# A change to a kernel

A Trainium2 kernel in Tile. Each change is traced through the code before it is run; then its result is given, and at the end why.

## The inputs

From the reference program:

~~~python
D_MODEL = 2048
BATCH = 1
SEQ = 256
DEPTH = 2
HEAD_DIM = 64
MIX_WIDTH = D_MODEL
A_WIDTH = MIX_WIDTH // 2
A_HEADS = A_WIDTH // HEAD_DIM
A_KV_HEADS = A_HEADS // 4
WINDOW = 128
B_WIDTH = MIX_WIDTH - A_WIDTH
POOL_WINDOWS = (2, 4, 8, 16)
POOL_GROUPS = len(POOL_WINDOWS)
POOL_GW = B_WIDTH // POOL_GROUPS
C_WIDTH = MIX_WIDTH // 2
C_HEADS = 4
C_DV = C_WIDTH // C_HEADS
C_DQK = C_DV // 2
C_CONV = 4
C_CHUNK = 64
FORGET_BIAS = 3.0
D_WIDTH = MIX_WIDTH - C_WIDTH
D_HEADS = D_WIDTH // HEAD_DIM
D_KV_HEADS = D_HEADS // 4
MOBA_BLOCK = 256
MOBA_TOPK = 3
MOBA_QCHUNK = 32
D_FF = 5632
FFN_CONV = 3
NORM_EPS = 1e-6
NEG_INF = -1e30
EVEN_IN = A_WIDTH + 2 * A_KV_HEADS * HEAD_DIM + B_WIDTH
ODD_IN = 2 * C_HEADS * C_DQK + 2 * C_WIDTH + 2 * C_HEADS + D_WIDTH + 2 * D_KV_HEADS * HEAD_DIM
N_EVEN = (DEPTH + 1) // 2
N_ODD = DEPTH // 2
kernel_name = 'hybrid_swa_pool_mlstm_moba_block'
_drawn_inputs = setup_inputs
def setup_inputs(seed: int = 0) -> dict:
    key = jax.random.key(seed)
    ks = jax.random.split(key, 25)
    D = D_MODEL
    def nrm(k, shape, s):
        return s * jax.random.normal(k, shape, jnp.float32)
    def gain(k, shape):
        return 1.0 + nrm(k, shape, 0.05)
    return {
        'x': nrm(ks[0], (BATCH, SEQ, D), 1.0),
        'c': nrm(ks[1], (BATCH, D), 1.0),
        'ada_w': nrm(ks[2], (DEPTH, D, 6 * D), D ** -0.5),
        'ada_b': nrm(ks[3], (DEPTH, 6 * D), 0.02),
        'norm_mix_pre': gain(ks[4], (DEPTH, D)),
        'norm_mix_post': gain(ks[5], (DEPTH, D)),
        'norm_ffn_pre': gain(ks[6], (DEPTH, D)),
        'norm_ffn_post': gain(ks[7], (DEPTH, D)),
        'ffn_w_up': nrm(ks[8], (DEPTH, D, 2 * D_FF), D ** -0.5),
        'ffn_conv_w': nrm(ks[9], (DEPTH, FFN_CONV, D_FF), FFN_CONV ** -0.5),
        'ffn_conv_b': nrm(ks[10], (DEPTH, D_FF), 0.02),
        'ffn_w_down': nrm(ks[11], (DEPTH, D_FF, D), D_FF ** -0.5),
        'ev_w_in': nrm(ks[12], (N_EVEN, D, EVEN_IN), D ** -0.5),
        'ev_w_out': nrm(ks[13], (N_EVEN, MIX_WIDTH, D), MIX_WIDTH ** -0.5),
        'ev_sinks': nrm(ks[14], (N_EVEN, A_HEADS), 1.0),
        'ev_pool_w': nrm(ks[15], (N_EVEN, POOL_GROUPS, POOL_GW, POOL_GW), POOL_GW ** -0.5),
        'ev_pool_b': nrm(ks[16], (N_EVEN, POOL_GROUPS, POOL_GW), 0.02),
        'ev_pool_scale': gain(ks[17], (N_EVEN, B_WIDTH)),
        'od_w_in': nrm(ks[18], (N_ODD, D, ODD_IN), D ** -0.5),
        'od_w_out': nrm(ks[19], (N_ODD, MIX_WIDTH, D), MIX_WIDTH ** -0.5),
        'od_conv_w': nrm(ks[20], (N_ODD, C_CONV, 2 * C_HEADS * C_DQK), C_CONV ** -0.5),
        'od_conv_b': nrm(ks[21], (N_ODD, 2 * C_HEADS * C_DQK), 0.02),
        'od_gate_b': jnp.concatenate([nrm(ks[22], (N_ODD, C_HEADS), 0.1),
                                      FORGET_BIAS + nrm(ks[23], (N_ODD, C_HEADS), 0.1)], axis=-1),
        'od_mh_norm': gain(ks[24], (N_ODD, C_WIDTH)),
    }
def setup_inputs(seed=0):
    import zlib
    import numpy as np
    out = dict(_drawn_inputs(seed))
    spreads = {}
    factors = {'ffn_conv_b': 6.084, 'ev_pool_b': 5.836, 'od_conv_b': 8.0, 'od_mh_norm': 13.896}
    for name, (base, spread) in spreads.items():
        noise = np.random.default_rng([zlib.crc32(name.encode()), seed]).standard_normal(out[name].shape)
        drawn = base * np.exp(spread * noise) if base else spread * noise
        out[name] = __import__('jax').numpy.asarray(drawn.astype(out[name].dtype))
    for name, factor in factors.items():
        out[name] = (out[name] * factor).astype(out[name].dtype)
    return out
~~~

## The kernel

This version passes the check below. Parts that the changes do not touch are left out, as marked.

~~~python
from contextlib import ExitStack
import numpy as np
import concourse.bass as bass
import concourse.tile as tile
from concourse import mybir
from concourse._compat import with_exitstack
F32 = mybir.dt.float32
F32R = mybir.dt.float32r
AF = mybir.ActivationFunctionType
OP = mybir.AluOpType
AX = mybir.AxisListType
PSUM = bass.MemoryType.PSUM
D = 2048
T = 256
NK = D // 128
FF = 5632
NF = FF // 128
EPS = 1e-6
FAR = -2.6e32
FF_CHUNKS = ((0, 12), (12, 12), (24, 12), (36, 8))
SLOTS = (3, 2)
EARLY = (3, 5, 7, 9, 10)
ATAG = "aw"
GR = 37
N0 = 12
N1 = 24
ADA_0 = 48
ADA_FIRST = 1.0
PACE_0 = (1.5,1.5,1,1,0.5)
ADA_PACE = (0.8, 0.5, 0.3)
SH_M, SC_M, GT_M, SH_F, SC_F, GT_F = range(6)
PE_Q = 0
DVE_ADA = ([(0, s, b) for b in range(4 * PE_Q, NK) for s in (SC_F, SH_F)] + [(0, GT_F, b) for b in range(NK)]
           + [(1, s, b) for s in (SC_M, SH_M, GT_M, SC_F, SH_F, GT_F) for b in range(NK)])
PAIRS = [(8 * t + j, 8 * t + 4 + j) for t in range(2) for j in range(4)]
HEADS = np.array([64 * h + e for pr in PAIRS for h in pr for e in range(64)])
def cols(v):
    return v.reshape(-1, 128).T
def w_tiles(w):
    k, m = w.shape
    return w.reshape(k // 128, 128, m // 128, 128).transpose(2, 1, 0, 3)
def w_halves(w):
    k, m = w.shape
    return w.reshape(2, 8, 128, m // 256, 256).transpose(3, 0, 2, 1, 4).reshape(-1, 128, 8, 256)
def w_quarters(w):
    k, m = w.shape
    w = w.reshape(4, 4, 128, m // 512, 4, 128).transpose(0, 3, 2, 4, 1, 5)
    return w.reshape(4, m // 512, 128, 16, 128)
def w_moving(w):
    k, m = w.shape
    return w.reshape(k // 512, 4, 128, m // 512, 512).transpose(3, 0, 2, 1, 4)
def ada_quarters(sc, sh):
    w = np.stack([sc.reshape(D, 4, 4, 4, 32), sh.reshape(D, 4, 4, 4, 32)], axis=4)
    w = w.transpose(1, 0, 3, 4, 2, 5).reshape(4, 8, 2, 128, 1024)
    return w.transpose(0, 1, 3, 2, 4)
class Smalls:
    def __init__(self):
        self.at, self.n = {}, 0
    def add(self, name, n):
        self.at[name] = (self.n, n)
        self.n += n
SM = Smalls()
# ... lines 63 to 69 left out
SM.add("pool_scale", 8)
SM.add("sinks", 16)
SM.add("od_w", 32)
SM.add("od_b", 8)
SM.add("mh", 8)
SM.add("gate_b", 2)
def lay_out(i):
    f = lambda n: np.asarray(i[n])
    a = {}
    a["x"] = f("x")[0]
    c = f("c")[0]
    a["c_col"] = cols(c)
    a["c_row"] = c[None]
    aw = f("ada_w")
    sec = lambda l, s: aw[l][:, s * D:(s + 1) * D]
    a["ada_m"] = ada_quarters(sec(0, SC_M), sec(0, SH_M))
    a["ada_f"] = ada_quarters(sec(0, SC_F), sec(0, SH_F))
    a["ada_g"] = sec(0, GT_M).reshape(D, NK, 4, 32).transpose(0, 2, 1, 3).reshape(NK, 128, D)
    a["ada_dve"] = np.stack([sec(l, s)[:, 128 * b:128 * b + 128].T for l, s, b in DVE_ADA])
    ev = f("ev_w_in")[0]
    a["ev_first"] = w_quarters(np.concatenate([ev[:, 1024:1280], ev[:, :1024][:, HEADS], ev[:, 1536:1792]], axis=1))
    a["ev_v"] = w_halves(ev[:, 1280:1536])
    a["ev_p"] = w_tiles(ev[:, 1792:])
    wo = f("ev_w_out")[0]
    a["ev_out"] = w_moving(np.concatenate([wo[:1024][HEADS], wo[1024:]]))
    a["pool_w"] = f("ev_pool_w")[0].reshape(4, 2, 128, 256).transpose(2, 0, 1, 3)
    od = f("od_w_in")[0]
    a["od_qk"] = w_tiles(od[:, :1024])
    a["od_v"] = w_halves(od[:, 1024:2048])
    a["od_o"] = w_tiles(od[:, 2048:3072])
    g = od[:, 3072:3080]
    z = np.zeros((D, 28), g.dtype)
    a["od_g"] = np.concatenate([g[:, :4], z, g[:, 4:]], axis=1).reshape(NK, 128, 36).transpose(1, 0, 2)
    q = od[:, 3080:4104][:, HEADS]
    a["od_first"] = w_quarters(np.concatenate([od[:, 4104:4360], q[:, :256]], axis=1))
    a["od_q"] = w_tiles(q[:, 256:])
    a["od_vd"] = w_halves(od[:, 4360:4616])
    wo = f("od_w_out")[0]
    a["od_out"] = w_moving(np.concatenate([wo[1024:][HEADS], wo[:1024]]))
    up, dn = f("ffn_w_up"), f("ffn_w_down")
    for l, n in ((0, N1), (1, 4)):
        pairs = up[l].reshape(D, 2, NF, 128)[:, ::-1, :n // 2].transpose(0, 2, 1, 3).reshape(D, 128 * n)
        a[f"up_first{l}"] = w_quarters(pairs)
    a["up"] = np.stack([w_tiles(up[l]) for l in range(2)])
    a["down"] = np.stack([w_moving(dn[l]) for l in range(2)])
    sm = np.zeros((128, SM.n), np.float32)
    def put(name, v):
        o, n = SM.at[name]
        sm[:, o:o + n] = v
# ... lines 119 to 137 left out
def trunk(ctx: ExitStack, tc: tile.TileContext, A, out):
    nc = tc.nc
    const = ctx.enter_context(tc.tile_pool(name="const", bufs=1))
    wst = ctx.enter_context(tc.tile_pool(name="wst", bufs=4))
    whp = ctx.enter_context(tc.tile_pool(name="whp", bufs=6))
    wlp = ctx.enter_context(tc.tile_pool(name="wlp", bufs=5))
    gr = ctx.enter_context(tc.tile_pool(name="gr", bufs=GR))
    sml = ctx.enter_context(tc.tile_pool(name="sml", bufs=4))
    pp = ctx.enter_context(tc.tile_pool(name="pp", bufs=8, space=PSUM))
    ALL = slice(None)
    def granule(dt=F32, shape=(128, 2, T)):
        return gr.tile(list(shape), dt, name="g", tag="g")
    def half(name, dt=F32):
        return sml.tile([128, T], dt, name=name, tag="t", bufs=4)
    def bank(shape):
        return pp.tile(list(shape), F32, name="ps", tag="ps")
    smalls = const.tile([128, SM.n], F32, name="smalls")
    c_col = const.tile([128, NK], F32, name="c_col")
    c_rep = const.tile([128, NK, 32], F32, name="c_rep")
    c_row = const.tile([128, D], F32, name="c_row")
    X = [const.tile([128, D], F32, name=f"x{t}") for t in range(2)]
    nc.sync.dma_start(c_col, A["c_col"])
    nc.scalar.activation(c_col, c_col, AF.Silu)
    nc.vector.tensor_copy(c_rep, c_col[:, :, None].to_broadcast([128, NK, 32]))
    def x_part(t, c):
        return X[t][:, 512 * c:512 * c + 512]
    def sm(name, j=None, n=1):
        o, w = SM.at[name]
        return smalls[:, o:o + w] if j is None else smalls[:, o + j:o + j + n]
    ones = const.tile([128, 128], F32, name="ones")
    nc.vector.memset(ones, 1.0)
    ones_r = const.tile([128, 128], F32R, name="ones_r")
    nc.vector.tensor_copy(ones_r, ones)
    ident = const.tile([128, 128], F32, name="ident")
    nc.gpsimd.affine_select(ident, ones, pattern=[[-1, 128]], compare_op=OP.is_equal, fill=0.0,
                            base=0, channel_multiplier=1)
    eps = const.tile([128, 1], F32, name="eps")
    nc.vector.memset(eps, EPS)
    dist = const.tile([128, 384], F32, name="dist")
    def distances(windowed):
        for q0, cs in ((0, slice(0, 128)), (128, slice(128, 384))):
            n = cs.stop - cs.start
            d = dist[:, cs]
            nc.gpsimd.iota(d, pattern=[[1, n]], base=-q0, channel_multiplier=-1, allow_small_or_imprecise_dtypes=True)
            nc.gpsimd.affine_select(d, d, pattern=[[-1, n]], compare_op=OP.is_ge, fill=FAR,
                                    base=q0, channel_multiplier=1)
            if windowed and q0:
                nc.gpsimd.affine_select(d, d, pattern=[[1, n]], compare_op=OP.is_gt, fill=FAR,
                                        base=128 - q0, channel_multiplier=-1)
        return dist
    after = const.tile([128, T], F32, name="after")
    nc.gpsimd.memset(after, 0.0)
    nc.gpsimd.affine_select(after, after, pattern=[[1, T]], compare_op=OP.is_ge, fill=-1e32,
                            base=0, channel_multiplier=-1)
    class Behind:
        gen, pace, due, count, fillers = iter(()), 0.0, 0.0, 0, []
        marks, marked = (), 0
        def push(self):
            with ExitStack() as after_norm:
                if self.marked > 0:
                    self.marked -= 1
                    for ins in self.marks:
                        after_norm.enter_context(tc.issue_after(ins))
                next(self.gen, None)
            self.count += 1
        def step(self):
            self.due += self.pace
            while self.due >= 1:
                self.due -= 1
                self.push()
            for f in list(self.fillers):
                if next(f, 1) == 1:
                    self.fillers.remove(f)
        def fill(self, f):
            self.fillers.append(f)
            return f
        def drain(self, *fs):
            for f in fs:
                for _ in f:
                    pass
                if f in self.fillers:
                    self.fillers.remove(f)
        def finish(self):
            for _ in self.gen:
                pass
    behind = Behind()
    def load(src, shape=(128, NK, 128), tag="w"):
        w = wst.tile(list(shape), F32, name="w", tag=tag, bufs=SLOTS[tag == "a"])
        nc.sync.dma_start(w, src)
        return w
    def split(src, hi, lo):
        nc.scalar.activation(hi, src, AF.Copy)
        nc.vector.tensor_tensor(lo, src, hi.bitcast(F32), op=OP.subtract)
    def load_split(src, shape=(128, NK, 128)):
        w = load(src, shape)
        n = shape[1]
        parts = []
        for i in range(2):
            a, b = (n // 2) * i, n if i else n // 2
            hi = whp.tile([128, b - a, shape[2]], F32R, name="whi", tag="whi")
            lo = wlp.tile([128, b - a, shape[2]], F32R, name="wlo", tag="wlo")
            split(w[:, a:b, :], hi, lo)
            parts.append((hi, lo))
        behind.step()
        def at(i):
            hi, lo = parts[i // (n // 2) if i < n else 1]
            i %= n // 2
            return hi[:, i, :], lo[:, i, :]
        return at
    def mm3(ps, lhs, rhs, first, last, **kw):
        (lh, ll), (rh, rl) = lhs, rhs
        nc.tensor.matmul(ps, lh, rh, start=first, stop=False, **kw)
        nc.tensor.matmul(ps, lh, rl, start=False, stop=False, **kw)
        nc.tensor.matmul(ps, ll, rh, start=False, stop=last, **kw)
    def products(srcs, act, nk=NK):
        W = [load_split(s, (128, nk, 128)) for s in srcs]
        PS = [bank((128, T)) for _ in srcs]
        for k in range(nk):
            for w, ps in zip(W, PS):
                mm3(ps, w(k), act(k), k == 0, k == nk - 1)
        return PS
    def first_products(name, norm, between, pre=()):
        groups = A[name].shape[1]
        acc = [bank((128, 2, T)) for _ in range(2 * groups)]
        PS = [acc[m // 2][:, m % 2, :] for m in range(4 * groups)]
        for q in range(4):
            norm.scale(slice(4 * q, 4 * q + 4))
            for k in range(4 * q, 4 * q + 4):
                norm.tile(k)
            with ExitStack() as behind_norm:
                if q == 0:
                    for ins in norm.marks:
                        behind_norm.enter_context(tc.issue_after(ins))
                W = list(pre) if q == 0 else []
                W += [load_split(A[name][q, g]) for g in range(len(W), groups)]
                for g in range(groups):
                    for k in range(4):
                        for m in range(4):
                            mm3(PS[4 * g + m], W[g](4 * m + k), norm.tile(4 * q + k),
                                q + k == 0 and m % 2 == 0, q == 3 and k == 3, skip_group_check=True)
                        between(q, 4 * g + k)
        return PS
    def first_halves(name, norm, between, pre, done):
        groups = A[name].shape[1] // 2
        n = 4 * groups
        def banks():
            acc = [bank((128, 2, T)) for _ in range(n // 2)]
            return acc, [acc[m // 2][:, m % 2, :] for m in range(n)]
        def part(PS, g, q, last, W=None):
            W = W or load_split(A[name][q, g])
            for k in range(4):
                for m in range(4):
                    mm3(PS[4 * (g % groups) + m], W(4 * m + k), norm.tile(4 * q + k),
                        q + k == 0 and m % 2 == 0, k == 3 and q == last, skip_group_check=True)
        def quarter(q):
            norm.scale(slice(4 * q, 4 * q + 4))
            for k in range(4 * q, 4 * q + 4):
                norm.tile(k)
        acc, PS = banks()
        for q in range(2):
            quarter(q)
            with ExitStack() as behind_norm:
                if q == 0:
                    for ins in norm.marks:
                        behind_norm.enter_context(tc.issue_after(ins))
                for g in range(groups):
                    part(PS, g, q, 1, pre[g] if q == 0 and g < len(pre) else None)
                    between()
        held = []
        for a in acc:
            h = granule()
            nc.scalar.activation(h, a, AF.Copy)
            held += [h[:, 0, :], h[:, 1, :]]
        acc, PS = banks()
        for q in range(4):
            if q > 1:
                quarter(q)
            for g in range(groups):
                part(PS, groups + g, q, 3)
                between()
        out = {}
        for m in range(n):
            out[n + m] = PS[m]
        yield out
        for g in range(groups):
            acc = [bank((128, 2, T)) for _ in range(2)]
            PS = {4 * g + m: acc[m // 2][:, m % 2, :] for m in range(4)}
            W = [load_split(A[name][q, g]) for q in (2, 3)]
            for q in (2, 3):
                for k in range(4):
                    for m in range(4):
                        mm3(PS[4 * g + m], W[q - 2](4 * m + k), norm.tile(4 * q + k),
                            q + k == 2 and m % 2 == 0, q == 3 and k == 3, skip_group_check=True)
            for m in PS:
                nc.vector.tensor_tensor(held[m], PS[m], held[m], op=OP.add)
            yield {m: held[m] for m in PS}
    def product(src, act):
        return products([src], act)[0]
    def drain(g):
        for _ in g:
            pass
    def tok(a, t):
        return tuple(p[:, 128 * t:128 * t + 128] for p in a)
    def product_tok(srcs, act, dst):
        ps = [bank((128, 256)) for _ in range(2)]
        for h, src in enumerate(srcs):
            w = load_split(src, (128, 8, 256))
            for k in range(8):
                for t in range(2):
                    mm3(ps[t], tok(act(8 * h + k), t), w(k), h + k == 0, h == 1 and k == 7)
        for t in range(2):
            nc.scalar.activation(dst[:, t, :], ps[t], AF.Copy)
    mod = {(l, s): const.tile([128, NK], F32, name=f"mod{l}{s}") for l in range(2) for s in range(6)}
    ada_b = lambda l, s: sm(f"ada_b{l}", s * NK, NK)
    def ada_pair(name, q, sc, sh):
        ps = bank((128, 8, 32))
        for k2 in range(8):
            w = load(A[name][q, k2], (128, 2, 1024), ATAG[k2 % 2] if sc == SC_M else "a")
            for r in range(2):
                k = 2 * k2 + r
                for j in range(4):
                    nc.tensor.matmul(ps[32 * j:32 * j + 32], c_rep[:, k, :], w[:, r, 256 * j:256 * j + 256],
                                     start=k == 0, stop=k == NK - 1, tile_position=(0, 32 * j))
            if k2 < 7:
                yield
        tr = sml.tile([128, 8, 32], F32, name="tr", tag="t", bufs=4)
        nc.vector.transpose(tr.rearrange("p a b -> p (a b)"), ps.rearrange("p a b -> p (a b)"))
        c = slice(4 * q, 4 * q + 4)
        for s, a in ((sc, 0), (sh, 4)):
            nc.vector.tensor_tensor(mod[0, s][:, c], tr[:, a:a + 4, 0], ada_b(0, s)[:, c], op=OP.add)
        yield
    def ada_gate():
        ps = bank((128, 512))
        for k in range(NK):
            w = load(A["ada_g"][k], (128, 1, D), "a")
            for j in range(4):
                nc.tensor.matmul(ps[32 * j:32 * j + 32, :], c_rep[:, k, :], w[:, 0, 512 * j:512 * j + 512],
                                 start=k == 0, stop=k == NK - 1, tile_position=(0, 32 * j))
            if k < NK - 1:
                yield
        for i in range(2):
            c = slice(8 * i, 8 * i + 8)
            tr = sml.tile([128, 8, 32], F32, name="tr", tag="t", bufs=4)
            nc.vector.transpose(tr.rearrange("p a b -> p (a b)"), ps[:, 256 * i:256 * i + 256])
            nc.vector.tensor_tensor(mod[0, GT_M][:, c], tr[:, :, 0], ada_b(0, GT_M)[:, c], op=OP.add)
        yield
    def ada_rows(n0, n1):
        for n in range(n0, n1):
            l, s, b = DVE_ADA[n]
            m = mod[l, s][:, b:b + 1]
            w = load(A["ada_dve"][n], (128, 1, D), "a")[:, 0, :]
            nc.vector.scalar_tensor_tensor(w, w, 1.0, c_row, op0=OP.mult, op1=OP.mult, accum_out=m)
            nc.vector.tensor_tensor(m, m, ada_b(l, s)[:, b:b + 1], op=OP.add)
            yield
    def rstd2(ss):
        st = sml.tile([128, 2, 2], F32, name="r2", tag="r2", bufs=3)
        m, r = st[:, 0, :], st[:, 1, :]
        nc.vector.tensor_reduce(m, ss, axis=AX.X, op=OP.add)
        root = nc.scalar.activation(m, m, AF.Sqrt, bias=eps, scale=1.0 / D)
        nc.vector.reciprocal(r, m)
        return r, root
    def sums():
        return sml.tile([128, 2, 4], F32, name="ss", tag="ss", bufs=4)
    def square_sum(src, acc):
        nc.scalar.activation(granule(shape=(128, 512)), src, AF.Square, accum_out=acc)
    class Norm:
        def __init__(self, ss, l, sc, sh, gain):
            r, root = rstd2(ss)
            self.diag = []
            for t in range(2):
                d = sml.tile([128, 128], F32, name="diag", tag="diag", bufs=2)
                last = nc.vector.tensor_scalar(d, ident, r[:, t:t + 1], None, op0=OP.mult)
                self.diag.append(d)
            self.marks = [root.ins, last.ins]
            behind.marks, behind.marked = self.marks, 4
            self.s = sml.tile([128, NK], F32, name="s", tag="s", bufs=2)
            self.sc, self.b, self.gain = mod[l, sc], mod[l, sh], sm(gain)
            self.H = {}
        def scale(self, c):
            nc.vector.scalar_tensor_tensor(self.s[:, c], self.sc[:, c], 1.0, self.gain[:, c], op0=OP.add, op1=OP.mult)
        def tile(self, k):
            if k not in self.H:
                ps = bank((128, T))
                for t in range(2):
                    nc.tensor.matmul(ps[:, 128 * t:128 * t + 128], X[t][:, 128 * k:128 * k + 128], self.diag[t],
                                     start=True, stop=True)
                h = half("h")
                nc.scalar.activation(h, ps, AF.Identity, scale=self.s[:, k:k + 1], bias=self.b[:, k:k + 1])
                g = granule(F32R)
                nc.vector.tensor_copy(g[:, 0, :], h)
                nc.vector.tensor_tensor(g[:, 1, :], h, g[:, 0, :].bitcast(F32), op=OP.subtract)
                self.H[k] = g[:, 0, :], g[:, 1, :]
            return self.H[k]
    def preload_sqrt(src):
        d = sml.tile([128, 1], F32, name="d", tag="d", bufs=1)
        nc.scalar.activation(d, src, AF.Sqrt)
    class Post:
        def __init__(self, l, gt, gain, then):
            self.l, self.gt, self.gain, self.then = l, gt, gain, then
            self.Y = {}
            self.ss = sums()
        def gates(self):
            a = sml.tile([128, NK], F32, name="a", tag="a", bufs=1)
            ar = sml.tile([128, 2, NK], F32R, name="ar", tag="ar", bufs=1)
            nc.vector.tensor_tensor(a, mod[self.l, self.gt], sm(self.gain), op=OP.mult)
            nc.vector.tensor_copy(ar[:, 0, :], a)
            nc.vector.tensor_tensor(ar[:, 1, :], a, ar[:, 0, :].bitcast(F32), op=OP.subtract)
            def diagonals(q):
                dg = []
                for e in range(2):
                    dg.append(granule(F32R, (128, 4, 128)))
                    nc.vector.tensor_tensor(dg[e], ident[:, None, :].to_broadcast([128, 4, 128]),
                                            ar[:, e, 4 * q:4 * q + 4].bitcast(F32)[:, :, None].to_broadcast([128, 4, 128]),
                                            op=OP.mult)
                return dg
            dg = diagonals(0)
            yield
            self.row = []
            for q in range(4):
                ps = bank((128, 512))
                for e in range(2):
                    nc.tensor.matmul(ps, ones_r, dg[e].rearrange("p a b -> p (a b)"), start=e == 0, stop=e == 1)
                if q < 3:
                    dg = diagonals(q + 1)
                self.row.append(granule(shape=(128, 512)))
                nc.scalar.activation(self.row[q], ps, AF.Copy)
                yield
        def take(self, c, PS, first, last):
            for t in range(2):
                ps = PS[t]
# ... lines 468 to 470 left out
                if first and last:
                    square_sum(ps, self.ss[:, t, c:c + 1])
                    nc.vector.tensor_tensor(y, ps, self.row[c], op=OP.mult)
                elif first:
                    nc.scalar.activation(y, ps, AF.Copy)
                else:
                    nc.vector.tensor_tensor(y, ps, y, op=OP.add)
                    if last:
                        square_sum(y, self.ss[:, t, c:c + 1])
                        nc.vector.tensor_tensor(y, y, self.row[c], op=OP.mult)
        def finish(self, each):
            r, _ = rstd2(self.ss)
            for c in range(4):
                for t in range(2):
                    x = x_part(t, c)
                    nc.vector.scalar_tensor_tensor(x, self.Y[c, t], r[:, t:t + 1], x, op0=OP.mult, op1=OP.add)
                    each(t, c, x)
        def finish_norm(self, *norm):
            ss = sums()
            self.finish(lambda t, c, x: square_sum(x, ss[:, t, c:c + 1]))
            return Norm(ss, *norm)
    def product_rows(srcs, acts, post, c, first, last):
        if last and post.l == 0 and post.gt == GT_M:
            behind.pace = PACE_0[1 + c]
        elif last and c == 3:
            behind.pace = 0
        if last and c == 1:
            post.filler = behind.fill(post.gates())
        ps = [bank((128, 512)) for _ in range(2)]
        n = len(acts)
        for q, src in enumerate(srcs):
            w = load_split(src, (128, 4, 512))
            if last and post.then and c == 3 and 4 * q + 4 == n:
                post.pre = [load_split(A[post.then][0, 0])]
            for k in range(4):
                a = acts[4 * q + k]
                for t in range(2):
                    mm3(ps[t], tok(a, t), w(k), q + k == 0, 4 * q + k == n - 1)
        if not last:
            post.take(c, ps, first, last)
        elif c == 0:
            post.held = ps
        else:
            if c == 1:
                behind.drain(post.filler)
                post.take(0, post.held, first, last)
            post.take(c, ps, first, last)
            if c == 2:
                preload_sqrt(post.ss[:, 0, 0:1])
    def key_halves(PS):
        kz = []
        for ps in PS:
            g = granule()
            nc.gpsimd.memset(g, 0.0)
            for e in range(2):
                nc.scalar.activation(g[64 * e:64 * e + 64, e, :], ps[64 * e:64 * e + 64, :], AF.Copy)
                kz.append(g[:, e, :])
        return kz
    def scores(q, kz, mask, h, sink):
        ps = bank((128, 384))
        nc.tensor.matmul(ps[:, 0:128], q[:, 0:128], kz[:, 0:128], start=True, stop=True)
        nc.tensor.matmul(ps[:, 128:384], q[:, 128:256], kz, start=True, stop=True)
        p = sml.tile([128, 384], F32, name="p", tag="p", bufs=6)
        nc.vector.scalar_tensor_tensor(p, mask, 2.0 ** (-(h + 1) / 2), ps, op0=OP.mult, op1=OP.add)
        st = sml.tile([128, 8], F32, name="st", tag="st", bufs=4)
# ... lines 536 to 553 left out
    def attention(Q, kz, v, mask, sinks, mix):
        P = None
        for t in range(len(PAIRS) + 1):
            while len(Q) <= min(t, len(PAIRS) - 1):
                yield
            PT = []
            if t:
                for p in P:
                    ps = bank((128, 384))
                    for i in range(3):
                        nc.tensor.transpose(ps[:, 128 * i:128 * i + 128], p[:, 128 * i:128 * i + 128], ident)
                    PT.append(sml.tile([128, 384], F32, name="pt", tag="p", bufs=6))
                    nc.scalar.activation(PT[-1], ps, AF.Copy)
            if t < len(PAIRS):
                P = [scores(Q[t], kz[h // 4], mask, h, None if sinks is None else sinks(h)) for h in PAIRS[t]]
            if t:
                po = bank((128, T))
                for e, h in enumerate(PAIRS[t - 1]):
                    o = po[64 * e:64 * e + 64]
                    vs = lambda i: v[:, i, 64 * (h // 4):64 * (h // 4) + 64]
                    nc.tensor.matmul(o, vs(0), PT[e][:, 0:256], start=True, stop=False, tile_position=(0, 64 * e))
                    nc.tensor.matmul(o[:, 128:256], vs(1), PT[e][:, 256:384], start=False, stop=True,
                                     tile_position=(0, 64 * e))
                split(po, *mix(t - 1))
            yield
    class Copies:
        def __init__(self):
            self.g, self.e = None, 1
        def new(self):
            self.e ^= 1
            if self.e == 0:
                self.g = granule()
            return self.g[:, self.e, :]
        def copy(self, ps, **kw):
            d = self.new()
            nc.scalar.activation(d, ps, AF.Copy, **kw)
            return d
    def new_mix():
        M = {}
        def mix(k):
            if k not in M:
                g = granule(F32R)
                M[k] = g[:, 0, :], g[:, 1, :]
            return M[k]
        return mix
    def tiles(name):
        a = A[name]
        return [a[i] for i in range(a.shape[0])]
    def project_out(name, mix, post):
        for c in range(4):
            product_rows([A[name][c, q] for q in range(4)], [mix(k) for k in range(NK)], post, c, True, True)
        return post
    def pool_consts():
        t = const.tile([128, 16], F32, name="pos")
        nc.gpsimd.iota(t, pattern=[[1, 16]], base=1, channel_multiplier=0, allow_small_or_imprecise_dtypes=True)
        r = const.tile([128, 4, 16], F32, name="rec")
        for g in range(4):
            nc.vector.tensor_scalar(r[:, g, :], t, float(2 << g), None, op0=OP.min)
        nc.vector.reciprocal(r, r)
        return r
    def pool_tile(g, ps, rec):
        pd = sml.tile([128, 16 + T], F32, name="pd", tag="p", bufs=6)
        nc.gpsimd.memset(pd[:, 0:16], 0.0)
        nc.scalar.activation(pd[:, 16:], ps, AF.Copy)
        s = pd
        for i in range(g + 1):
            n, lag = (2 << i) - 1, 1 << i
            z = sml.tile([128, 16 + T], F32, name="pz", tag="p", bufs=6)
            nc.gpsimd.tensor_tensor(z[:, n:], s[:, n:], s[:, n - lag:16 + T - lag], op=OP.add)
            s = z
        d = half("pdiff")
        nc.vector.scalar_tensor_tensor(d, s[:, 16:], 1.0 / (2 << g), pd[:, 16:], op0=OP.mult, op1=OP.subtract)
        nc.vector.tensor_tensor(d[:, 0:16], s[:, 16:32], rec[:, g, :], op=OP.mult)
        nc.vector.tensor_tensor(d[:, 0:16], d[:, 0:16], pd[:, 16:32], op=OP.subtract)
        return d
    def pool_group(g, ds, pw, mix):
        for m in range(2):
            ps = bank((128, T))
            for k in range(2):
                nc.tensor.matmul(ps, pw[:, g, k, 128 * m:128 * m + 128], ds[k], start=k == 0, stop=k == 1)
            j = 2 * g + m
            y = half("py")
            nc.vector.tensor_scalar(y, ps, sm("pool_b", j), sm("pool_scale", j), op0=OP.add, op1=OP.mult)
            split(y, *mix(8 + j))
    def even_layer():
        quarters = [ada_pair("ada_m", q, SC_M, SH_M) for q in range(4)]
        for _ in range(4):
            next(quarters[0])
        for t in range(2):
            for c in range(4):
                nc.sync.dma_start(x_part(t, c), A["x"][128 * t:128 * t + 128, 512 * c:512 * c + 512])
        nc.sync.dma_start(smalls, A["smalls"])
        ss = sums()
        for t in range(2):
            for c in range(4):
                square_sum(x_part(t, c), ss[:, t, c:c + 1])
        norm = Norm(ss, 0, SC_M, SH_M, "norm_mix_pre0")
        drain(quarters[0])
        def between(q, g):
            if q == 0 and g == 4:
                nc.sync.dma_start(c_row, A["c_row"].to_broadcast([128, D]))
                nc.scalar.activation(c_row, c_row, AF.Silu)
            if q < 3 and g in EARLY:
                next(quarters[q + 1])
            if q < 3 and g == N0 - 1:
                drain(quarters[q + 1])
        PS = first_products("ev_first", norm, between)
        act = norm.tile
        kz = key_halves(PS[0:2])
        Q = Copies()
        Q = [Q.copy(ps, scale=0.125) for ps in PS[2:10]]
        behind.pace = PACE_0[0]
        v = granule()
        product_tok(tiles("ev_v"), act, v)
        rec = pool_consts()
        pw = load(A["pool_w"], (128, 4, 2, 256))
        mix = new_mix()
        att = behind.fill(attention(Q, kz, v, distances(True), lambda h: sm("sinks", h), mix))
        ds = [pool_tile(0, PS[10], rec), pool_tile(0, PS[11], rec)]
        next(att)
        pool_group(0, ds, pw, mix)
        src = tiles("ev_p")
        for g in range(1, 4):
            ds = []
            for e in range(2):
                ps = product(src[2 * g - 2 + e], act)
                ds.append(pool_tile(g, ps, rec))
            pool_group(g, ds, pw, mix)
        post = Post(0, GT_M, "norm_mix_post0", "up_first0")
        behind.drain(att)
        return project_out("ev_out", mix, post)
    def gate_rows(act):
        w = load_split(A["od_g"], (128, NK, 36))
        ps = bank((128, T))
        for k in range(NK):
            mm3(ps[0:36, :], w(k), act(k), k == 0, k == NK - 1)
        raw = granule(shape=(128, T))
        nc.gpsimd.memset(raw, 0.0)
        nc.scalar.activation(raw[0:36, :], ps[0:36, :], AF.Copy)
        return raw
    def gates(raw, res):
        pf = bank((128, T))
        nc.tensor.matmul(pf[0:4, :], ident[:, 32:36], raw, start=True, stop=True)
        fi = granule()
        f, i = fi[0:4, 0, :], fi[0:4, 1, :]
        gb = sm("gate_b")
        nc.vector.tensor_scalar(f, pf[0:4, :], gb[0:4, 1:2], None, op0=OP.add)
        nc.vector.tensor_scalar(i, raw[0:4, :], gb[0:4, 0:1], None, op0=OP.add)
        ea = granule()
        e, lf = ea[0:4, 0, :], ea[0:4, 1, :]
        nc.scalar.activation(e, f, AF.Abs)
        nc.scalar.activation(e, e, AF.Exp, scale=-1.0)
        nc.scalar.activation(e, e, AF.Ln, bias=1.0)
        nc.vector.scalar_tensor_tensor(lf, f, 0.0, e, op0=OP.min, op1=OP.subtract)
        bm = granule()
        zero, b = bm[0:4, 0, :], bm[0:4, 1, :]
        nc.vector.memset(zero, 0.0)
        nc.vector.tensor_tensor_scan(b, lf, zero, 0.0, op0=OP.add, op1=OP.add)
        gm = granule()
        nc.gpsimd.memset(gm, 0.0)
        ib = granule(shape=(128, T))
        nc.gpsimd.memset(ib, 0.0)
        nc.vector.tensor_tensor(ib[0:4, :], i, b, op=OP.subtract)
        nc.vector.tensor_tensor_scan(gm[0:4, 0, :], ib[0:4, :], zero, 0.0, op0=OP.max, op1=OP.max)
        nc.vector.tensor_tensor(gm[0:4, 1, :], b, gm[0:4, 0, :], op=OP.add)
        yield
        yield
        pc = bank((128, 2, 4))
        for t in range(2):
            nc.tensor.matmul(pc[:, t, :], ib[:, 128 * t:128 * t + 128], ident[:, 0:4], start=True, stop=True)
        ibc = sml.tile([128, 2, 4], F32, name="ibc", tag="ibc", bufs=1)
        nc.vector.tensor_copy(ibc, pc)
        res += [gm, ibc]
    def mlstm(QK, V, gates, done):
        W, FL, NUM, SUM = {}, {}, {}, {}
# ... lines 729 to 732 left out
        def weights(h):
            q, k = QK[h], QK[4 + h]
            sel = sml.tile([128, 128], F32, name="sel", tag="t", bufs=4)
# ... lines 736 to 738 left out
            w = sml.tile([128, 384], F32, name="wd", tag="p", bufs=6)
# ... lines 740 to 769 left out
        def squares(h):
            pr = bank((128, T))
            for m in range(2):
                nc.tensor.matmul(pr, ones, SUM[h][:, m, :], start=m == 0, stop=m == 1)
            SUM[h] = keep.copy(pr)
# ... lines 775 to 792 left out
    def odd_layer(norm, pre):
        def between(q, g):
            if q == 1:
                behind.pace = ADA_PACE[1]
        PS = first_products("od_first", norm, between, pre)
        act = norm.tile
        kz = key_halves(PS[:2])
        Q = []
        qc = Copies()
        for ps in PS[2:]:
# ... lines 803 to 805 left out
        mix = new_mix()
        att = behind.fill(attention(Q, kz, v, distances(False), None, mix))
        for src in tiles("od_q"):
            Q.append(qc.copy(product(src, act), scale=0.125))
        G = []
        gate = behind.fill(gates(gate_rows(act), G))
        keep = Copies()
        QK = []
        for t, src in enumerate(tiles("od_qk")):
# ... lines 815 to 825 left out
        src = tiles("od_v")
        C, V = [], []
# ... lines 828 to 833 left out
        O = Copies()
        os = []
        post = Post(1, GT_M, "norm_mix_post1", "up_first1")
        def finish(t):
            c, o = C[t // 2][:, t % 2, :], os[t]
            nc.vector.scalar_tensor_tensor(c, c, sm("mh", t), o, op0=OP.mult, op1=OP.mult)
            split(c, *mix(8 + t))
        n = 0
        for t, src in enumerate(tiles("od_o")):
# ... lines 843 to 852 left out
    def ffn(l, norm, pre):
        act = norm.tile
        post = Post(l, GT_F, f"norm_ffn_post{l}", None if l else "od_first")
# ... lines 856 to 869 left out
        for ci, (f0, n) in enumerate(FF_CHUNKS):
            hid, PS = {}, []
            if ci == 0:
                def between(q, g):
                    if l == 0 and q < 2 and behind.count < ADA_0 and (g % 2 or (q, g) > (1, 8)):
                        behind.push()
                    while (l, q, g) == (0, 1, N0 - 1) and behind.count < ADA_0:
                        behind.push()
                    if q == 2:
                        behind.pace = ADA_PACE[2 * l]
                def behind_half():
                    if behind.count < ADA_0:
                        behind.due += ADA_FIRST
                        while behind.due >= 1:
                            behind.due -= 1
                            behind.push()
                    else:
                        behind.pace = ADA_PACE[0]
                if l == 0:
                    ready = first_halves("up_first0", norm, behind_half, pre, None)
                    for some in ready:
                        for m in sorted(some)[::2]:
                            hid[m // 2] = gated(m // 2, some[m], some[m + 1])
                    behind.pace = ADA_PACE[0]
                else:
                    PS = first_products(f"up_first{l}", norm, between, pre)
            for f in range(f0, f0 + n):
                if f in hid:
                    continue
                if 2 * f < len(PS):
                    pg, pu = PS[2 * f:2 * f + 2]
                else:
                    pg = product(up[NF + f], act)
                    pu = product(up[f], act)
                hid[f] = gated(f, pg, pu)
            hid = [hid[f] for f in range(f0, f0 + n)]
            last = ci == len(FF_CHUNKS) - 1
            for c in range(4):
                product_rows([dn[c, f0 // 4 + q] for q in range(n // 4)], hid, post, c, ci == 0, last)
        return post
    def turns(*gens):
        gens = list(gens)
        while gens:
            for g in list(gens):
                if next(g, 1) == 1:
                    gens.remove(g)
                else:
                    yield
    def chain(*gens):
        for g in gens:
            yield from g
    behind.gen = chain(chain(ada_gate(), chain(*(ada_pair("ada_f", q, SC_F, SH_F) for q in range(PE_Q)), ada_rows(0, NK))),
                       ada_rows(NK, len(DVE_ADA)))
    post = even_layer()
    for l in range(2):
        if l:
            norm = post.finish_norm(1, SC_M, SH_M, "norm_mix_pre1")
            post = odd_layer(norm, post.pre)
        norm = post.finish_norm(l, SC_F, SH_F, f"norm_ffn_pre{l}")
        post = ffn(l, norm, post.pre)
    post.finish(lambda t, c, x: nc.sync.dma_start(out[128 * t:128 * t + 128, 512 * c:512 * c + 512], x))
def kernel(**inputs):
    import concourse.bacc as _bacc
    from concourse.bass_utils import run_bass_kernel_spmd as _run
    nc = _bacc.Bacc("TRN2", target_bir_lowering=False, num_devices=1)
    arrays, aps = {}, {}
    for name, a in lay_out(inputs).items():
        arrays[f"in_{name}_dram"] = a
        aps[name] = nc.dram_tensor(f"in_{name}_dram", a.shape, mybir.dt.from_np(a.dtype), kind="ExternalInput").ap()
    out = nc.dram_tensor("out_0_dram", (T, D), F32, kind="ExternalOutput").ap()
    with tile.TileContext(nc) as tc:
        trunk(tc, aps, out)
    r = _run(nc, [arrays], core_ids=[0])
    return np.asarray(r.results[0]["out_0_dram"])[None]
~~~

## The check

Each version is built for the chip and then run in the instruction-level simulator with its race detector on. The run must end, and the outputs must be finite and agree with the reference within bounds. A version can fail by a data race, a semaphore race, a deadlock, NaN or inf, wrong values, a read of memory that it has not written, or a refusal by the build. The simulator fills memory that was never written with NaN and refuses most reads of bytes that still belong to an earlier tile. Tile gives a tile its slot at its first write; tiles of one tag take their slots in the order in which the code first writes them, while other ready work may be reordered; a deadlock over slots is found when the kernel is built. The race detector takes semaphore waits and drains, with what follows from them, as order. Queue order serves between TensorE's matmuls and transposes, except in the row-tile case below; on another engine it does not order a compute instruction's write after an earlier compute instruction's read, whatever the distance. It also counts as data races, when nothing orders them, two engines on one PSUM bank and 32-partition quadrant, reads included; two matmuls from different row tiles of one tiling mode into one bank and quadrant; and two Pool instructions in which different Q7 cores both read or both write the same 16 partitions, the cores being counted from each operand's start partition. A wait on an engine's compute instruction covers its earlier compute instructions. Most reads of SBUF or PSUM bytes last written under another tensor's name are refused, padding included.

## Change 1, to the kernel above

~~~diff
--- before.py
+++ after.py
@@ -19,15 +19,20 @@
 FAR = -2.6e32
 FF_CHUNKS = ((0, 12), (12, 12), (24, 12), (36, 8))
 SLOTS = (3, 2)
-EARLY = (3, 5, 7, 9, 10)
+EARLY = (3, 8, 13, 18, 23, 28, 33)
 ATAG = "aw"
 GR = 37
 N0 = 12
 N1 = 24
 ADA_0 = 48
-ADA_FIRST = 1.0
-PACE_0 = (1.5,1.5,1,1,0.5)
-ADA_PACE = (0.8, 0.5, 0.3)
+ADA_FIRST = 0.5
+PRE = 4
+MARK = 2
+MARKED = 4
+QUIET = 3
+PACE_0 = (2, 2, 2, 2, 1, 1, 1, 1)
+EV_ORDER = (0, 1, 2, 3, 4), (3, 4, 2, 0, 1)
+ADA_PACE = (0.8, 0.2, 0.3)
 SH_M, SC_M, GT_M, SH_F, SC_F, GT_F = range(6)
 PE_Q = 0
 DVE_ADA = ([(0, s, b) for b in range(4 * PE_Q, NK) for s in (SC_F, SH_F)] + [(0, GT_F, b) for b in range(NK)]
@@ -87,11 +92,11 @@
     a["ada_g"] = sec(0, GT_M).reshape(D, NK, 4, 32).transpose(0, 2, 1, 3).reshape(NK, 128, D)
     a["ada_dve"] = np.stack([sec(l, s)[:, 128 * b:128 * b + 128].T for l, s, b in DVE_ADA])
     ev = f("ev_w_in")[0]
-    a["ev_first"] = w_quarters(np.concatenate([ev[:, 1024:1280], ev[:, :1024][:, HEADS], ev[:, 1536:1792]], axis=1))
-    a["ev_v"] = w_halves(ev[:, 1280:1536])
-    a["ev_p"] = w_tiles(ev[:, 1792:])
+    w = w_quarters(np.concatenate([ev[:, 1024:1280], ev[:, :1024][:, HEADS], ev[:, 1536:], ev[:, 1280:1536]], axis=1))
+    v = w[:, 4, :, 8:].reshape(4, 128, 2, 4, 128).swapaxes(2, 3).reshape(4, 128, 8, 128)
+    a["ev_first"] = np.concatenate([w, np.concatenate([w[:, 4, :, :8], v], axis=2)[:, None]], axis=1)[:, [0, 1, 2, 3, 5]]
     wo = f("ev_w_out")[0]
-    a["ev_out"] = w_moving(np.concatenate([wo[:1024][HEADS], wo[1024:]]))
+    a["ev_out"] = w_moving(np.concatenate([wo[1024:], wo[:1024][HEADS]]))
     a["pool_w"] = f("ev_pool_w")[0].reshape(4, 2, 128, 256).transpose(2, 0, 1, 3)
     od = f("od_w_in")[0]
     a["od_qk"] = w_tiles(od[:, :1024])
@@ -158,6 +163,7 @@
     X = [const.tile([128, D], F32, name=f"x{t}") for t in range(2)]
     nc.sync.dma_start(c_col, A["c_col"])
     nc.scalar.activation(c_col, c_col, AF.Silu)
+    c_parts = [granule(shape=(1, 512)) for _ in range(4)]
     nc.vector.tensor_copy(c_rep, c_col[:, :, None].to_broadcast([128, NK, 32]))
     def x_part(t, c):
         return X[t][:, 512 * c:512 * c + 512]
@@ -208,6 +214,15 @@
             for f in list(self.fillers):
                 if next(f, 1) == 1:
                     self.fillers.remove(f)
+        def need(self, l, s, b):
+            if (l, s, b) == (0, GT_M, NK - 1):
+                n = NK
+            elif (l, s, b) in DVE_ADA:
+                n = NK + 1 + DVE_ADA.index((l, s, b))
+            else:
+                return
+            while self.count < n:
+                self.push()
         def fill(self, f):
             self.fillers.append(f)
             return f
@@ -239,10 +254,11 @@
             split(w[:, a:b, :], hi, lo)
             parts.append((hi, lo))
         behind.step()
-        def at(i):
-            hi, lo = parts[i // (n // 2) if i < n else 1]
-            i %= n // 2
-            return hi[:, i, :], lo[:, i, :]
+        def at(i, m=1):
+            i, j = divmod(i, n // 2)
+            if m == 1:
+                return tuple(p[:, j, :] for p in parts[i])
+            return tuple(p[:, j:j + m, :].rearrange("p a b -> p (a b)") for p in parts[i])
         return at
     def mm3(ps, lhs, rhs, first, last, **kw):
         (lh, ll), (rh, rl) = lhs, rhs
@@ -277,6 +293,38 @@
                                 q + k == 0 and m % 2 == 0, q == 3 and k == 3, skip_group_check=True)
                         between(q, 4 * g + k)
         return PS
+    def first_of_all(name, norm, between):
+        fixed = [bank((128, 2, T)) for _ in range(4)]
+        held = [granule() for _ in range(6)]
+        for q in range(4):
+            norm.scale(slice(4 * q, 4 * q + 4))
+            for k in range(4 * q, 4 * q + 4):
+                norm.tile(k)
+            with ExitStack() as behind_norm:
+                if q == 0:
+                    for ins in norm.marks:
+                        behind_norm.enter_context(tc.issue_after(ins))
+                for n, g in enumerate(EV_ORDER[q == 3]):
+                    W = load_split(A[name][q, g])
+                    for h in range(2):
+                        stay = g < 2
+                        ps = fixed[2 * g + h] if stay else bank((128, 2, T))
+                        for k in range(4):
+                            act = norm.tile(4 * q + k)
+                            for j in range(2):
+                                flags = (k == 0 and j == 0 and not (stay and q), k == 3 and not (stay and q < 3))
+                                if (g, h) == (4, 1):
+                                    mm3(ps[:, j, :], tok(act, j), W(8 + 2 * k, 2), *flags, skip_group_check=True)
+                                else:
+                                    mm3(ps[:, j, :], W(8 * h + 4 * j + k), act, *flags, skip_group_check=True)
+                            between(q, 8 * n + 4 * h + k)
+                        if not stay:
+                            to = held[2 * g - 4 + h]
+                            if q == 0:
+                                nc.scalar.activation(to, ps, AF.Copy)
+                            else:
+                                nc.vector.tensor_tensor(to, ps, to, op=OP.add)
+        return [t[:, j, :] for t in fixed + held for j in range(2)], held[5]
     def first_halves(name, norm, between, pre, done):
         groups = A[name].shape[1] // 2
         n = 4 * groups
@@ -409,11 +457,14 @@
                 last = nc.vector.tensor_scalar(d, ident, r[:, t:t + 1], None, op0=OP.mult)
                 self.diag.append(d)
             self.marks = [root.ins, last.ins]
-            behind.marks, behind.marked = self.marks, 4
+            behind.marks, behind.marked = self.marks, MARKED
             self.s = sml.tile([128, NK], F32, name="s", tag="s", bufs=2)
+            self.sections = (l, sc), (l, sh)
             self.sc, self.b, self.gain = mod[l, sc], mod[l, sh], sm(gain)
             self.H = {}
         def scale(self, c):
+            for s in self.sections:
+                behind.need(*s, c.stop - 1)
             nc.vector.scalar_tensor_tensor(self.s[:, c], self.sc[:, c], 1.0, self.gain[:, c], op0=OP.add, op1=OP.mult)
         def tile(self, k):
             if k not in self.H:
@@ -425,7 +476,9 @@
                 nc.scalar.activation(h, ps, AF.Identity, scale=self.s[:, k:k + 1], bias=self.b[:, k:k + 1])
                 g = granule(F32R)
                 nc.vector.tensor_copy(g[:, 0, :], h)
-                nc.vector.tensor_tensor(g[:, 1, :], h, g[:, 0, :].bitcast(F32), op=OP.subtract)
+                done = nc.vector.tensor_tensor(g[:, 1, :], h, g[:, 0, :].bitcast(F32), op=OP.subtract)
+                if k == MARK:
+                    behind.marks, behind.marked = [done.ins], MARKED
                 self.H[k] = g[:, 0, :], g[:, 1, :]
             return self.H[k]
     def preload_sqrt(src):
@@ -437,6 +490,7 @@
             self.Y = {}
             self.ss = sums()
         def gates(self):
+            behind.need(self.l, self.gt, NK - 1)
             a = sml.tile([128, NK], F32, name="a", tag="a", bufs=1)
             ar = sml.tile([128, 2, NK], F32R, name="ar", tag="ar", bufs=1)
             nc.vector.tensor_tensor(a, mod[self.l, self.gt], sm(self.gain), op=OP.mult)
@@ -490,9 +544,7 @@
             self.finish(lambda t, c, x: square_sum(x, ss[:, t, c:c + 1]))
             return Norm(ss, *norm)
     def product_rows(srcs, acts, post, c, first, last):
-        if last and post.l == 0 and post.gt == GT_M:
-            behind.pace = PACE_0[1 + c]
-        elif last and c == 3:
+        if last and c == 3 and (post.l, post.gt) != (0, GT_M):
             behind.pace = 0
         if last and c == 1:
             post.filler = behind.fill(post.gates())
@@ -500,7 +552,9 @@
         n = len(acts)
         for q, src in enumerate(srcs):
             w = load_split(src, (128, 4, 512))
-            if last and post.then and c == 3 and 4 * q + 4 == n:
+            if last and c == 3 and 4 * q + 4 * QUIET >= n:
+                behind.pace = 0
+            if last and post.then and c == 3 and 4 * q + PRE == n:
                 post.pre = [load_split(A[post.then][0, 0])]
             for k in range(4):
                 a = acts[4 * q + k]
@@ -634,7 +688,7 @@
             j = 2 * g + m
             y = half("py")
             nc.vector.tensor_scalar(y, ps, sm("pool_b", j), sm("pool_scale", j), op0=OP.add, op1=OP.mult)
-            split(y, *mix(8 + j))
+            split(y, *mix(j))
     def even_layer():
         quarters = [ada_pair("ada_m", q, SC_M, SH_M) for q in range(4)]
         for _ in range(4):
@@ -643,6 +697,8 @@
             for c in range(4):
                 nc.sync.dma_start(x_part(t, c), A["x"][128 * t:128 * t + 128, 512 * c:512 * c + 512])
         nc.sync.dma_start(smalls, A["smalls"])
+        for i in range(4):
+            nc.sync.dma_start(c_parts[i], A["c_row"][:, 512 * i:512 * i + 512])
         ss = sums()
         for t in range(2):
             for c in range(4):
@@ -651,37 +707,40 @@
         drain(quarters[0])
         def between(q, g):
             if q == 0 and g == 4:
-                nc.sync.dma_start(c_row, A["c_row"].to_broadcast([128, D]))
-                nc.scalar.activation(c_row, c_row, AF.Silu)
+                for i in range(4):
+                    ps = bank((128, 512))
+                    nc.tensor.matmul(ps, ones[0:1, :], c_parts[i], start=True, stop=True)
+                    nc.scalar.activation(c_row[:, 512 * i:512 * i + 512], ps, AF.Silu)
             if q < 3 and g in EARLY:
                 next(quarters[q + 1])
-            if q < 3 and g == N0 - 1:
+            if q < 3 and g == 39:
                 drain(quarters[q + 1])
-        PS = first_products("ev_first", norm, between)
-        act = norm.tile
+        PS, v = first_of_all("ev_first", norm, between)
         kz = key_halves(PS[0:2])
         Q = Copies()
-        Q = [Q.copy(ps, scale=0.125) for ps in PS[2:10]]
-        behind.pace = PACE_0[0]
-        v = granule()
-        product_tok(tiles("ev_v"), act, v)
+        Q = [Q.copy(ps, scale=0.125) for ps in PS[2:8]]
+        for ps in PS[8:10]:
+            nc.scalar.activation(ps, ps, AF.Copy, scale=0.125)
+            Q.append(ps)
         rec = pool_consts()
         pw = load(A["pool_w"], (128, 4, 2, 256))
         mix = new_mix()
-        att = behind.fill(attention(Q, kz, v, distances(True), lambda h: sm("sinks", h), mix))
-        ds = [pool_tile(0, PS[10], rec), pool_tile(0, PS[11], rec)]
-        next(att)
-        pool_group(0, ds, pw, mix)
-        src = tiles("ev_p")
-        for g in range(1, 4):
-            ds = []
-            for e in range(2):
-                ps = product(src[2 * g - 2 + e], act)
-                ds.append(pool_tile(g, ps, rec))
-            pool_group(g, ds, pw, mix)
+        behind.pace = PACE_0[0]
+        att = behind.fill(attention(Q, kz, v, distances(True), lambda h: sm("sinks", h), lambda t: mix(8 + t)))
+        for g in range(4):
+            pool_group(g, [pool_tile(g, PS[10 + 2 * g + e], rec) for e in range(2)], pw, mix)
+            if g == 0:
+                next(att)
         post = Post(0, GT_M, "norm_mix_post0", "up_first0")
-        behind.drain(att)
-        return project_out("ev_out", mix, post)
+        for half in range(2):
+            if half:
+                behind.drain(att)
+            for c in range(4):
+                behind.pace = PACE_0[4 * half + c]
+                k = 8 * half
+                product_rows([A["ev_out"][c, 2 * half + q] for q in range(2)], [mix(k + i) for i in range(8)],
+                             post, c, not half, bool(half))
+        return post
     def gate_rows(act):
         w = load_split(A["od_g"], (128, NK, 36))
         ps = bank((128, T))
@@ -907,19 +966,10 @@
             for c in range(4):
                 product_rows([dn[c, f0 // 4 + q] for q in range(n // 4)], hid, post, c, ci == 0, last)
         return post
-    def turns(*gens):
-        gens = list(gens)
-        while gens:
-            for g in list(gens):
-                if next(g, 1) == 1:
-                    gens.remove(g)
-                else:
-                    yield
     def chain(*gens):
         for g in gens:
             yield from g
-    behind.gen = chain(chain(ada_gate(), chain(*(ada_pair("ada_f", q, SC_F, SH_F) for q in range(PE_Q)), ada_rows(0, NK))),
-                       ada_rows(NK, len(DVE_ADA)))
+    behind.gen = chain(ada_gate(), ada_rows(0, len(DVE_ADA)))
     post = even_layer()
     for l in range(2):
         if l:
~~~

### Trace

1. The diff in order.
- Constants: `EARLY` has seven entries, `ADA_FIRST` is 0.5, and `PRE`, `MARK`, `MARKED`, `QUIET`, `EV_ORDER` and a longer `PACE_0` appear.
- `lay_out`: `ev_first` holds all 2560 columns in five groups, `ev_v` and `ev_p` go, and the rows of `ev_out` are swapped.
- `c_parts`: four `[1,512]` tiles of tag `g`.
- `Behind.need`: pushes until a count is reached.
- `at(i, m)`: can return merged blocks.
- `first_of_all`: four fixed banks, rotating banks, six `held` granules.
- `Norm`/`Post`: `need` calls and a new mark.
- `product_rows`: pace and `PRE`.
- `pool_group`: writes `mix(j)`.
- `even_layer`: `c_row` through TensorE, no `ev_v`/`ev_p` products, two halves of output projection.
- `turns` is removed and `behind.gen` is flattened.

2. Weight layout. The columns are k 256, q 1024, pool 1024, v 256, which is 2560 = 5·512. `w_quarters` gives (4,5,128,16,128) with inner index 4m+k. For group 4, m = 0,1 is the last pool group and m = 2,3 is v. `v` reshapes to (2,4) and swaps, so its index is 2k+m. The join on axis 2 gives 16 blocks, the join on axis 1 gives six groups, and `[0, 1, 2, 3, 5]` keeps the remade one. `W(8 + 2 * k, 2)` does `divmod(8+2k, 8)` = (1, 2k). At k=3 it takes blocks 6:8 of the second half, 256 contiguous columns. Other callers have n = 4, 8 or 16 with i < n, so `divmod` agrees with the old indexing.

3. Do the accumulation flags survive two regions in one bank? In a rotating bank the order is k=0: j=0, then j=1. Only k=0, j=0 carries `start`. The Trainium skill's PSUM page says the first matmul clears the written bits of the whole bank on its quadrants, so j=1 finds clear bits and overwrites, then accumulates. Fixed banks start only at q=0 (`not (stay and q)`), so q=1..3 add. The q=3 order (3,4,2,0,1) changes no start. For (4,1), lhs is 128 tokens and rhs is 256 v columns, so `ps[:, j, :]` is token tile j by v, the form `v[:, i, ...]` needs. The flags are sound.

4. Who gets which result? A non-stay bank goes to `held[2g-4+h]`: (2,0) to 0, (4,1) to 5. The list is `fixed` PS 0..7, then `held` 8..19. q=0 is `activation(to, ps, Copy)`, a first write; later quarters add one PSUM and one SBUF input, which VectorE may do. Keys are 0,1; queries 2..9; pool group g has 10+2g+e, up to 17; v is `held[5]`. Queries 8,9 are scaled in place in SBUF by ScalarE, once each.

5. Could eight banks lock up? At q=0 four `norm.tile` banks are written and evacuated first. Then come fixed[0], the ada bank at index 3, and fixed[1]. At index 4 (n=0, h=1, k=0) four broadcast banks are written: 3 held, 5 free, each evacuated by its own Silu. Later there are 4 fixed + 1 ada, leaving 3 for rotation. A rotating bank is released by its copy or add, which depends on nothing later. The ada bank closes at index 39 = 8·4+4+3, the final index. Before q+1 its bank is free.

6. Are the ada quarters complete? `ada_pair` yields after k2=0..6, seven times; the seven `EARLY` indices run exactly those, and the drain at 39 does k2=7, the transpose and both adds, before `norm.scale` of the next quarter. For q=0, `drain(quarters[0])` precedes.

7. `c_row`: each `c_parts[i]` is written by a DMA of `A["c_row"][:, 512i:...]`, (1,512), before its matmul. `ones[0:1, :]` is K=1, M=128, and 512 fp32 columns fill one bank. Times 1.0 broadcasts c. Could its row tile clash with others in one bank? Each bank's earlier tile is read out first, and the next writer waits for the Silu. All four slices of `c_row` are written in q=0, ahead of any `ada_rows`.

8. `need`. `ada_gate` yields 15 times in the loop, and push 16 does k=15 and the tail: count NK matches. Each row takes one push, so row index r is done at 17+r. Even-layer pushes: half 0 gives 8 splits at pace 2 = 16. Half 1 gives six in c=0..2 and one in c=3 before `behind.pace = 0`: 23. `gates` needs 16, already met. FFN `scale` of quarter 0 wants (0,SC_F,3), index 6, n=23, and (0,SH_F,3), n=24, so one push is forced. The last need is (1,GT_F,15): 16+1+143 = 160 = 16+144, the generator's length. `need` runs from fillers or `scale`, never inside `gen`, so there is no reentry. For (0,SC_M) it returns. `issue_after(done.ins)` points only back to an instruction already traced, so it closes no cycle among the traced dependencies; slots are counted apart.

9. The granule pool has 37 slots. In `first_of_all`: 16 H + 6 held + 4 `c_parts` = 26, plus transients. In half 0: 16 mix, 8 Y, held[0], v, 2 kz, 3 Q = 31. H has no reader after `first_of_all`. In half 1 attention is drained and only `mix(8)` to `mix(15)` are still read: 8 + 8 + 4 rows + up to 4 diagonals = 24. It fits.

10. Tag `p`, 6 slots: `next(att)` after g=0 holds two P while `pool_tile` runs with at most three live (pd, s, z): 5. During attention, PT 2 + P 2 fit. Tag `t`, 4: two ds and one py. Weight splits: at c=3, q=1 the current split and `pre` use 4 of 5 `wlo` slots.

11. Output projection. `ev_out` rows 0..1023 are pool, matching `mix(j)`, j=0..7; then heads, matching `mix(8 + t)`. `[c, 2*half+q]` with `mix(8*half+i)` pairs them. Half 0 has first=True, last=False: `take` copies. Half 1 adds, squares and multiplies by the row; c=0 is held until `gates` is drained at c=1. With n=8, the stop flag falls at q=1, k=3, and `PRE` matches q=1, so `post.pre` exists. The allocation of `y` in `take` is left out; the FFN uses the same first/last split. `half` becomes a local in `even_layer`, which never calls the function `half`; `pool_tile` and `pool_group` see the outer one.

12. Is `turns` or an `ev_v` read still needed? No printed line uses either. The left-out lines of `mlstm` and `odd_layer` cannot be judged.

13. Weighing. No fault was found. The riskiest new access is the second region j=1 of the rotating and v banks, written without `start`; `k == 0 and j == 0` clears the whole bank first and closes it. Next is `mod` read by `scale`, closed by `while self.count < n`. Residual doubt lies in scheduling of slots and in unseen lines. The forecast is a pass.

Verdict before the run: it passes the check (chance of passing: 85 in 100).

### Result

The version passed the check.

## Why change 1 passed

A near version read memory that it had not written, or went out of bounds:

~~~text
RuntimeError: Attempt to read data for sbuf tensor mod02_101 (id: 20) accessed memory that's uninitialized
~~~

From that version to this one (the hunks that bear on the fault; 10 others are left out):

~~~diff
--- before.py
+++ after.py
@@ -26,7 +26,12 @@
 N1 = 24
 ADA_0 = 48
-ADA_FIRST = 1.0
-PACE_0 = (1.0,1,1,1,0)
-ADA_PACE = (0.8, 0.5, 0.3)
+ADA_FIRST = 0.5
+PRE = 4
+MARK = 2
+MARKED = 4
+QUIET = 3
+PACE_0 = (2, 2, 2, 2, 1, 1, 1, 1)
+EV_ORDER = (0, 1, 2, 3, 4), (3, 4, 2, 0, 1)
+ADA_PACE = (0.8, 0.2, 0.3)
 SH_M, SC_M, GT_M, SH_F, SC_F, GT_F = range(6)
 PE_Q = 0
@@ -209,4 +215,13 @@
                 if next(f, 1) == 1:
                     self.fillers.remove(f)
+        def need(self, l, s, b):
+            if (l, s, b) == (0, GT_M, NK - 1):
+                n = NK
+            elif (l, s, b) in DVE_ADA:
+                n = NK + 1 + DVE_ADA.index((l, s, b))
+            else:
+                return
+            while self.count < n:
+                self.push()
         def fill(self, f):
             self.fillers.append(f)
@@ -410,9 +458,12 @@
                 self.diag.append(d)
             self.marks = [root.ins, last.ins]
-            behind.marks, behind.marked = self.marks, 4
+            behind.marks, behind.marked = self.marks, MARKED
             self.s = sml.tile([128, NK], F32, name="s", tag="s", bufs=2)
+            self.sections = (l, sc), (l, sh)
             self.sc, self.b, self.gain = mod[l, sc], mod[l, sh], sm(gain)
             self.H = {}
         def scale(self, c):
+            for s in self.sections:
+                behind.need(*s, c.stop - 1)
             nc.vector.scalar_tensor_tensor(self.s[:, c], self.sc[:, c], 1.0, self.gain[:, c], op0=OP.add, op1=OP.mult)
         def tile(self, k):
@@ -438,4 +491,5 @@
             self.ss = sums()
         def gates(self):
+            behind.need(self.l, self.gt, NK - 1)
             a = sml.tile([128, NK], F32, name="a", tag="a", bufs=1)
             ar = sml.tile([128, 2, NK], F32R, name="ar", tag="ar", bufs=1)
@@ -491,7 +545,5 @@
             return Norm(ss, *norm)
     def product_rows(srcs, acts, post, c, first, last):
-        if last and post.l == 0 and post.gt == GT_M:
-            behind.pace = PACE_0[1 + c]
-        elif last and c == 3:
+        if last and c == 3 and (post.l, post.gt) != (0, GT_M):
             behind.pace = 0
         if last and c == 1:
@@ -652,35 +708,38 @@
         def between(q, g):
             if q == 0 and g == 4:
-                nc.sync.dma_start(c_row, A["c_row"].to_broadcast([128, D]))
-                nc.scalar.activation(c_row, c_row, AF.Silu)
+                for i in range(4):
+                    ps = bank((128, 512))
+                    nc.tensor.matmul(ps, ones[0:1, :], c_parts[i], start=True, stop=True)
+                    nc.scalar.activation(c_row[:, 512 * i:512 * i + 512], ps, AF.Silu)
             if q < 3 and g in EARLY:
                 next(quarters[q + 1])
-            if q < 3 and g == N0 - 1:
+            if q < 3 and g == 39:
                 drain(quarters[q + 1])
-        PS = first_products("ev_first", norm, between)
-        act = norm.tile
+        PS, v = first_of_all("ev_first", norm, between)
         kz = key_halves(PS[0:2])
         Q = Copies()
-        Q = [Q.copy(ps, scale=0.125) for ps in PS[2:10]]
-        behind.pace = PACE_0[0]
-        v = granule()
-        product_tok(tiles("ev_v"), act, v)
+        Q = [Q.copy(ps, scale=0.125) for ps in PS[2:8]]
+        for ps in PS[8:10]:
+            nc.scalar.activation(ps, ps, AF.Copy, scale=0.125)
+            Q.append(ps)
         rec = pool_consts()
         pw = load(A["pool_w"], (128, 4, 2, 256))
         mix = new_mix()
-        att = behind.fill(attention(Q, kz, v, distances(True), lambda h: sm("sinks", h), mix))
-        ds = [pool_tile(0, PS[10], rec), pool_tile(0, PS[11], rec)]
-        next(att)
-        pool_group(0, ds, pw, mix)
-        src = tiles("ev_p")
-        for g in range(1, 4):
-            ds = []
-            for e in range(2):
-                ps = product(src[2 * g - 2 + e], act)
-                ds.append(pool_tile(g, ps, rec))
-            pool_group(g, ds, pw, mix)
+        behind.pace = PACE_0[0]
+        att = behind.fill(attention(Q, kz, v, distances(True), lambda h: sm("sinks", h), lambda t: mix(8 + t)))
+        for g in range(4):
+            pool_group(g, [pool_tile(g, PS[10 + 2 * g + e], rec) for e in range(2)], pw, mix)
+            if g == 0:
+                next(att)
         post = Post(0, GT_M, "norm_mix_post0", "up_first0")
-        behind.drain(att)
-        return project_out("ev_out", mix, post)
+        for half in range(2):
+            if half:
+                behind.drain(att)
+            for c in range(4):
+                behind.pace = PACE_0[4 * half + c]
+                k = 8 * half
+                product_rows([A["ev_out"][c, 2 * half + q] for q in range(2)], [mix(k + i) for i in range(8)],
+                             post, c, not half, bool(half))
+        return post
     def gate_rows(act):
         w = load_split(A["od_g"], (128, NK, 36))
~~~

The easiest place to break is the gate vector `mod[0, GT_M]`, which `ada_gate` writes only on its 16th push, through two adds after 15 yields, while `Post.gates` reads it as a filler at `c == 1` of the output projection. The rule comes from the code and the message: those pushes must be traced before the read, or the tile has no writer yet.

The near version has `PACE_0 = (1.0,1,1,1,0)`. Two `load_split` calls in `product_tok` and six in `product` give 8 pushes, and the four loads of `c == 0` give 12. At `c == 1` the first load's `step` makes push 13 and then advances the filler, so `a` is formed from `mod[0, GT_M]` with `ada_gate` unfinished. The message names `mod02_101`, which fits `mod02`, the tile of layer 0 and `GT_M`.

The kernel before change 1 had no guard either, but paces of 1.5 gave 12 + 6 = 18 pushes by then. Change 1 gives 8 loads at pace 2 in the first half, hence 16 pushes, and two more at `c == 0`. Independently, `behind.need(self.l, self.gt, NK - 1)` pushes until `self.count` is 16. At these paces that call makes no push, but it removes the dependence on the pace. The same method forces push 24 before the first FFN `scale`.

The trace in hindsight. The forecast was right. Step 8 decided it: it counted `ada_gate` at 16 pushes, half 0 at 16, half 1 at 7 for 23, and the first FFN `scale` needs at 23 and 24. Recounted, these hold, as does the last need of 160 against a generator of 16 + 144. Step 13 ranked the j=1 bank region above the `mod` reads, although the near version failed on `mod`; step 8 had already closed that read. Step 11 leans on the left-out allocation of `y` in `take`, and `mlstm` and `odd_layer` were left unjudged. The pass settles, for build and simulator, the slot totals of steps 5, 9 and 10 and the left-out lines; a chip was not run.

To carry over. Where background work is paced by a counter and a foreground reader needs its result, count the pushes made before that read on the actual call sequence whenever paces or load calls change, or find the explicit catch-up that guarantees them.
